# SBUF placement of the attention key tensors (`kl`, its view `kg`, and `kh`) within the attention scope

A Trainium2 kernel in raw Bass, reviewed for correctness before it was run.

## The reference

~~~python
import math
import jax, jax.numpy as jnp
from jax import lax
import numpy as np
D_MODEL = 1024
BATCH = 1
SEQ = 1024
DEPTH = 1
DEC_BATCH = 1
DEC_SEQ = 32
PAST_LEN = 512
CHUNK = 64
N_HEADS = 16
N_KV_HEADS = 4
HEAD_DIM = 64
GROUP = N_HEADS // N_KV_HEADS
ROT_DIM = HEAD_DIM // 4
ROPE_THETA = 500000.0
WINDOW = 128
WIN_CHUNKS = WINDOW // CHUNK
ATTN_SCALE = HEAD_DIM ** -0.5
LRU_WIDTH = D_MODEL
LRU_BLOCKS = 16
LRU_BLOCK_DIM = LRU_WIDTH // LRU_BLOCKS
LRU_C = 8.0
CONV_W = 4
D_FF = -(-8 * D_MODEL // (3 * 256)) * 256
Q_W = N_HEADS * HEAD_DIM
KV_W = N_KV_HEADS * HEAD_DIM
N_IN = Q_W + 2 * KV_W + 2 * LRU_WIDTH + 2 * D_MODEL
IN_SPLITS = (Q_W, Q_W + KV_W, Q_W + 2 * KV_W, Q_W + 2 * KV_W + LRU_WIDTH, Q_W + 2 * KV_W + 2 * LRU_WIDTH)
RMS_EPS = 1e-6
NEG_INF = -1e30
kernel_name = "hybrid_swa_sink_rglru_streaming_step"
def rms_norm(x, g):
    x32 = x.astype(jnp.float32)
    y = x32 * lax.rsqrt(jnp.mean(x32 * x32, axis=-1, keepdims=True) + RMS_EPS)
    return (y * g.astype(jnp.float32)).astype(x.dtype)
def partial_rope(x, positions):
    freqs = ROPE_THETA ** (-jnp.arange(0, ROT_DIM, 2, dtype=jnp.float32) / ROT_DIM)
    ang = positions.astype(jnp.float32)[:, None] * freqs[None, :]
    cos = jnp.cos(ang)[None, :, None, :]
    sin = jnp.sin(ang)[None, :, None, :]
    xr = x[..., :ROT_DIM].astype(jnp.float32)
    x1, x2 = xr[..., : ROT_DIM // 2], xr[..., ROT_DIM // 2:]
    rot = jnp.concatenate([x1 * cos - x2 * sin, x2 * cos + x1 * sin], axis=-1)
    return jnp.concatenate([rot.astype(x.dtype), x[..., ROT_DIM:]], axis=-1)
def sink_attend(q, k, v, mask, sinks):
    s = jnp.einsum('bnqkgd,bnskd->bnkgqs', q, k).astype(jnp.float32) * ATTN_SCALE
    s = jnp.where(mask[None, :, None, None, :, :], s, NEG_INF)
    sink = sinks.astype(jnp.float32).reshape(N_KV_HEADS, GROUP)[:, :, None, None]
    m = jnp.maximum(jnp.max(s, axis=-1, keepdims=True), sink)
    p = jnp.exp(s - m)
    den = jnp.sum(p, axis=-1, keepdims=True) + jnp.exp(sink - m)
    p = (p / den).astype(v.dtype)
    return jnp.einsum('bnkgqs,bnskd->bnqkgd', p, v)
def shift_chunks(xb, j):
    if j == 0:
        return xb
    return jnp.concatenate([jnp.zeros_like(xb[:, :j]), xb[:, :-j]], axis=1)
def banded_window_attention(q, k, v, sinks):
    B, T = q.shape[:2]
    nc = T // CHUNK
    qb = q.reshape(B, nc, CHUNK, N_KV_HEADS, GROUP, HEAD_DIM)
    kb = k.reshape(B, nc, CHUNK, N_KV_HEADS, HEAD_DIM)
    vb = v.reshape(B, nc, CHUNK, N_KV_HEADS, HEAD_DIM)
    shifts = list(range(WIN_CHUNKS - 1, -1, -1))
    kk = jnp.concatenate([shift_chunks(kb, j) for j in shifts], axis=2)
    vv = jnp.concatenate([shift_chunks(vb, j) for j in shifts], axis=2)
    cidx = jnp.arange(nc)
    mask = jnp.concatenate(
        [jnp.broadcast_to((cidx >= j)[:, None, None], (nc, CHUNK, CHUNK)) for j in shifts], axis=-1)
    o = sink_attend(qb, kk, vv, mask, sinks)
    return o.reshape(B, T, N_HEADS, HEAD_DIM)
def cached_window_attention(q, k, v, k_cache, v_cache, sinks, positions):
    B, T = q.shape[:2]
    kk = jnp.concatenate([k_cache.astype(k.dtype), k], axis=1)
    vv = jnp.concatenate([v_cache.astype(v.dtype), v], axis=1)
    kpos = PAST_LEN - WINDOW + jnp.arange(WINDOW + T)
    qc = positions // CHUNK
    kc = kpos // CHUNK
    mask = (kc[None, :] > qc[:, None] - WIN_CHUNKS) & (kc[None, :] <= qc[:, None])
    o = sink_attend(q.reshape(B, 1, T, N_KV_HEADS, GROUP, HEAD_DIM), kk[:, None], vv[:, None], mask[None], sinks)
    return o.reshape(B, T, N_HEADS, HEAD_DIM), kk[:, -WINDOW:], vv[:, -WINDOW:]
def lin_combine(left, right):
    a1, b1 = left
    a2, b2 = right
    return a1 * a2, a2 * b1 + b2
def rg_lru(xc, h0, w_rg, b_rg, w_ig, b_ig, lru_lambda, stream_start):
    B, T, _ = xc.shape
    xb = xc.reshape(B, T, LRU_BLOCKS, LRU_BLOCK_DIM)
    r = jax.nn.sigmoid((jnp.einsum('btnd,nde->btne', xb, w_rg).reshape(B, T, LRU_WIDTH) + b_rg).astype(jnp.float32))
    i = jax.nn.sigmoid((jnp.einsum('btnd,nde->btne', xb, w_ig).reshape(B, T, LRU_WIDTH) + b_ig).astype(jnp.float32))
    log_a = -LRU_C * r * jax.nn.softplus(-lru_lambda.astype(jnp.float32))
    a = jnp.exp(log_a)
    mult = jnp.sqrt(-jnp.expm1(2.0 * log_a))
    if stream_start:
        mult = mult.at[:, 0].set(1.0)
    b = mult * i * xc.astype(jnp.float32)
    b = b.at[:, 0].add(a[:, 0] * h0.astype(jnp.float32))
    _, h = lax.associative_scan(lin_combine, (a, b), axis=1)
    return h.astype(xc.dtype), h[:, -1].astype(xc.dtype)
def trunk_layer(x, positions, k_cache, v_cache, conv_state, h0, stream_start,
                attn_norm, w_in, q_norm, k_norm, sinks, conv_w, conv_b, w_rg, b_rg, w_ig, b_ig,
                lru_lambda, w_attn_out, w_lru_out, w_o, ffn_norm, w_gate_up, w_down):
    B, T, _ = x.shape
    xn = rms_norm(x, attn_norm)
    z = xn @ w_in
    q, k, v, xl, yg, gl = jnp.split(z, IN_SPLITS, axis=-1)
    q = partial_rope(rms_norm(q.reshape(B, T, N_HEADS, HEAD_DIM), q_norm), positions)
    k = partial_rope(rms_norm(k.reshape(B, T, N_KV_HEADS, HEAD_DIM), k_norm), positions)
    v = v.reshape(B, T, N_KV_HEADS, HEAD_DIM)
    if k_cache is None:
        o = banded_window_attention(q, k, v, sinks)
        k_buf, v_buf = k[:, -WINDOW:], v[:, -WINDOW:]
    else:
        o, k_buf, v_buf = cached_window_attention(q, k, v, k_cache, v_cache, sinks, positions)
    attn_branch = o.reshape(B, T, Q_W) @ w_attn_out
    xp = jnp.concatenate([conv_state.astype(xl.dtype), xl], axis=1)
    xc = conv_b + xp[:, 0:T] * conv_w[0]
    for j in range(1, CONV_W):
        xc = xc + xp[:, j:j + T] * conv_w[j]
    new_conv = xp[:, -(CONV_W - 1):]
    h, h_last = rg_lru(xc, h0, w_rg, b_rg, w_ig, b_ig, lru_lambda, stream_start)
    lru_branch = (h * jax.nn.gelu(yg)) @ w_lru_out
    g_a, g_b = jnp.split(jax.nn.sigmoid(gl), 2, axis=-1)
    x = x + (g_a * attn_branch + g_b * lru_branch) @ w_o
    gate, up = jnp.split(rms_norm(x, ffn_norm) @ w_gate_up, 2, axis=-1)
    x = x + (jax.nn.silu(gate) * up) @ w_down
    return x, k_buf, v_buf, new_conv, h_last
def setup_inputs(seed: int = 0) -> dict:
    key = jax.random.key(seed)
    ks = jax.random.split(key, 26)
    f32 = jnp.float32
    nrm = lambda k, shape, s: jax.random.normal(k, shape, f32) * s
    u = jax.random.uniform(ks[16], (DEPTH, LRU_WIDTH), f32, minval=0.9, maxval=0.999)
    base = u ** (1.0 / LRU_C)
    lru_lambda = jnp.log(base) - jnp.log1p(-base)
    return {
        "x_prompt": nrm(ks[0], (BATCH, SEQ, D_MODEL), 1.0),
        "x_sample": nrm(ks[1], (DEC_BATCH, DEC_SEQ, D_MODEL), 1.0),
        "cache_k": nrm(ks[2], (DEPTH, DEC_BATCH, WINDOW, N_KV_HEADS, HEAD_DIM), 1.0),
        "cache_v": nrm(ks[3], (DEPTH, DEC_BATCH, WINDOW, N_KV_HEADS, HEAD_DIM), 1.0),
        "state_conv": nrm(ks[4], (DEPTH, DEC_BATCH, CONV_W - 1, LRU_WIDTH), 1.0),
        "state_lru": nrm(ks[5], (DEPTH, DEC_BATCH, LRU_WIDTH), 0.5),
        "attn_norm": 1.0 + nrm(ks[6], (DEPTH, D_MODEL), 0.05),
        "w_in": nrm(ks[7], (DEPTH, D_MODEL, N_IN), D_MODEL ** -0.5),
        "q_norm": 1.0 + nrm(ks[8], (DEPTH, HEAD_DIM), 0.05),
        "k_norm": 1.0 + nrm(ks[9], (DEPTH, HEAD_DIM), 0.05),
        "sinks": nrm(ks[10], (DEPTH, N_HEADS), 0.5),
        "conv_w": nrm(ks[11], (DEPTH, CONV_W, LRU_WIDTH), CONV_W ** -0.5),
        "conv_b": nrm(ks[12], (DEPTH, LRU_WIDTH), 0.01),
        "w_rg": nrm(ks[13], (DEPTH, LRU_BLOCKS, LRU_BLOCK_DIM, LRU_BLOCK_DIM), LRU_BLOCK_DIM ** -0.5),
        "b_rg": nrm(ks[14], (DEPTH, LRU_WIDTH), 0.01),
        "w_ig": nrm(ks[15], (DEPTH, LRU_BLOCKS, LRU_BLOCK_DIM, LRU_BLOCK_DIM), LRU_BLOCK_DIM ** -0.5),
        "b_ig": nrm(ks[17], (DEPTH, LRU_WIDTH), 0.01),
        "lru_lambda": lru_lambda,
        "w_attn_out": nrm(ks[18], (DEPTH, Q_W, D_MODEL), Q_W ** -0.5),
        "w_lru_out": nrm(ks[19], (DEPTH, LRU_WIDTH, D_MODEL), LRU_WIDTH ** -0.5),
        "w_o": nrm(ks[20], (DEPTH, D_MODEL, D_MODEL), D_MODEL ** -0.5),
        "ffn_norm": 1.0 + nrm(ks[21], (DEPTH, D_MODEL), 0.05),
        "w_gate_up": nrm(ks[22], (DEPTH, D_MODEL, 2 * D_FF), D_MODEL ** -0.5),
        "w_down": nrm(ks[23], (DEPTH, D_FF, D_MODEL), D_FF ** -0.5),
    }
def reference(x_prompt, x_sample, cache_k, cache_v, state_conv, state_lru,
              attn_norm, w_in, q_norm, k_norm, sinks, conv_w, conv_b, w_rg, b_rg, w_ig, b_ig,
              lru_lambda, w_attn_out, w_lru_out, w_o, ffn_norm, w_gate_up, w_down):
    Bp, Tp, _ = x_prompt.shape
    Bs, Ts, _ = x_sample.shape
    pos_p = jnp.arange(Tp)
    pos_s = PAST_LEN + jnp.arange(Ts)
    conv0 = jnp.zeros((Bp, CONV_W - 1, LRU_WIDTH), x_prompt.dtype)
    h0 = jnp.zeros((Bp, LRU_WIDTH), x_prompt.dtype)
    xp, xs = x_prompt, x_sample
    kp_l, vp_l, cp_l, hp_l = [], [], [], []
    ks_l, vs_l, cs_l, hs_l = [], [], [], []
    for l in range(DEPTH):
        w = (attn_norm[l], w_in[l], q_norm[l], k_norm[l], sinks[l], conv_w[l], conv_b[l], w_rg[l], b_rg[l],
             w_ig[l], b_ig[l], lru_lambda[l], w_attn_out[l], w_lru_out[l], w_o[l], ffn_norm[l],
             w_gate_up[l], w_down[l])
        xp, kb, vb, cb, hb = trunk_layer(xp, pos_p, None, None, conv0, h0, True, *w)
        kp_l.append(kb); vp_l.append(vb); cp_l.append(cb); hp_l.append(hb)
        xs, kb, vb, cb, hb = trunk_layer(xs, pos_s, cache_k[l], cache_v[l], state_conv[l], state_lru[l], False, *w)
        ks_l.append(kb); vs_l.append(vb); cs_l.append(cb); hs_l.append(hb)
    return (xp, xs,
            jnp.stack(kp_l), jnp.stack(vp_l), jnp.stack(cp_l), jnp.stack(hp_l),
            jnp.stack(ks_l), jnp.stack(vs_l), jnp.stack(cs_l), jnp.stack(hs_l))
_drawn_inputs = setup_inputs
def setup_inputs(seed=0):
    import zlib
    import numpy as np
    out = dict(_drawn_inputs(seed))
    spreads = {}
    factors = {'q_norm': 8.0, 'sinks': 64.0, 'b_rg': 23.002, 'b_ig': 8.0}
    for name, (base, spread) in spreads.items():
        noise = np.random.default_rng([zlib.crc32(name.encode()), seed]).standard_normal(out[name].shape)
        drawn = base * np.exp(spread * noise) if base else spread * noise
        out[name] = __import__('jax').numpy.asarray(drawn.astype(out[name].dtype))
    for name, factor in factors.items():
        out[name] = (out[name] * factor).astype(out[name].dtype)
    return out
~~~

## The kernel before

This version failed with a data race:

~~~text
RaceCondition: Single-core race (core 0)
WRITE(t2raw) without proper synchronization with prior op WRITE(ot) which is DVE instruction #951, but this WRITE is only synchronized with DVE instructions through #950.
Prior Instruction I-18754 : DVE TensorCopy wait:S[attended]>=68 out=[dt.float32@ot_set+3136:[[4224, 128], [1056, 2], [1, 32]]] in=[dt.float32@bank6_set:[[512, 128], [1, 64]]]  update:S[o_copied]++1
Current Instruction I-18758 : DVE TensorTensor wait:S[x_sums]>=1 out=[dt.float32@t2raw_set:[[2112, 128], [1, 2112]]] in=[dt.float32@acc_set+4752:[[8448, 128], [1056, 4], [1, 528]], dt.float32@acc_set+528:[[8448, 128], [1056, 4], [1, 528]]] op=AluOpType.subtract  update:S[x_sums]++1
~~~

Parts that the change does not touch are left out, as marked.

~~~python
import math
from contextlib import ExitStack
import numpy as np
import concourse.bass as bass
from concourse import mybir
D = 1024
SEQ, DEC = 1024, 32
T = SEQ + DEC
PAST = 512
CHUNK, WINDOW, HD, KVH = 64, 128, 64, 4
ROT, THETA = HD // 4, 500000.0
FF = 2816
EPS = 1e-6
P = 128
KC = D // P
NB = 3
BW = T // NB
CONV = 4
XPW = T + 2 * (CONV - 1)
SX0, SX1 = SEQ + CONV - 1, SEQ + 2 * (CONV - 1)
GROUPS = KVH
FFI = FF // P // 2
UW = 1024
KV_CACHED = CHUNK
KW = SEQ + KV_CACHED + DEC
AU = SEQ // CHUNK + 1
ASLOTS = AU + 3
SIDE_MM = 4 * 3 * KC * NB
START_MM, SLOT_MM, LATE_MM = 66, 11, 6
RING_A = 4
(V_G1, V_G2, V_W0, V_W1, V_W2, V_W3, V_CB, V_BR, V_BI, V_LAM, V_S0, V_S1, V_S2, V_H0, V_SP, V_NSP) = range(16)
NV_IN, NV = 14, 16
C_ID, C_ONE, C_BLK, C_PERM, C_VEC = 0, P, 2 * P, 3 * P, 4 * P
C_GAIN = C_VEC + KC * NV_IN
C_SINK = C_GAIN + 2
C_END = C_SINK + D // P
HT = 32
# ... lines 38 to 48 left out
        self.at -= per * first
    def leave(self, trips):
        assert self.at == self.entry - self.per * self.first + self.per, "the loop's body advances by `per`"
        self.at, self.reg = self.entry + self.per * trips, None
    def value(self, plus=0):
        return self.at + plus if self.reg is None else self.reg * self.per + (self.at + plus)
class Job:
    def __init__(self, bank, before, after, unit, done):
        self.bank, self.before, self.after, self.unit, self.done = bank, before, after, unit, done
class Plan:
    def __init__(self, job_done, unit_done):
        self.job_done, self.unit_done = job_done, unit_done
        self.uses = [Count() for _ in range(6)]
        self.jobs, self.units, self.bank, self.banks = Count(), Count(), 0, 6
    def ring(self, banks):
        self.bank, self.banks = 0, banks
    def take(self, last=False):
        b = self.bank
        self.bank = (b + 1) % self.banks
        u = self.uses[b]
        if last:
            done = (self.unit_done, self.units.value(1))
        else:
            done = (self.job_done, self.jobs.value(1))
        job = Job(b, u.value(), u.value(1), self.units.value(), done)
        u.add()
        (self.units if last else self.jobs).add()
        return job
def step_mm(i):
    return START_MM + SLOT_MM * i + LATE_MM * (i >= 2)
L_FRONT = 6
FRONT_UNITS = (0, 1, 2, 4, 3, 5)
V_FIRST = 4
JOBS_L = 4 * NB + 4 * NB
KG_DMAS, VG_DMAS = 16 * 4, 16 * 5
PAIR_ROWS = ROT // 2
TURNED = (13, 14, 17, 20, 23)
V_PAIR = 12
A_UNIT, B_UNIT, Q_UNIT = (46, 47, 50, 53, 56, 59, 62, 65), 38, (36, 48, 54, 60)
EARLY = [(8 * _g - 2 if _g else 0) + u for _g in range(GROUPS) for u in FRONT_UNITS] + [30, 31, 34, 35, 36, 37]
SIDE_UNIT = len(EARLY)
for _g in range(GROUPS):
    EARLY += [A_UNIT[2 * _g], B_UNIT + 2 * _g, B_UNIT + 2 * _g + 1, A_UNIT[2 * _g + 1]]
    EARLY += [Q_UNIT[_g + 1], Q_UNIT[_g + 1] + 1] if _g < GROUPS - 1 else []
EARLY_N = len(EARLY)
WLO_UNITS, WAO_UNITS = (12, 20, 28, 32), (51, 57, 63, 66)
WO_UNIT, FF_UNIT = 68, 68 + KC
HALF = T // 2
QB = HALF // 2
KQ = 4
SLOTS = 4
PRODUCTS = 7
F_TILES = FF // P
LRU_OUT, ATTN_OUT, OUT, GATE_UP, DOWN = 0, 1, 2, 3, 4
DOWN_ROWS = (4, 4, 3)
PHASES = DOWN + len(DOWN_ROWS)
PAIRS = (KC // 2, KC // 2, KC // 2, F_TILES) + (KC // 2,) * len(DOWN_ROWS)
PHASE_FIRST = tuple(sum(PAIRS[:t]) for t in range(PHASES + 1))
N_PAIRS = PHASE_FIRST[PHASES]
PLAIN = PHASE_FIRST[GATE_UP]
PLAIN_ORDER = ((0, 0, 0), (0, 0, 1), (0, 1, 1), (0, 1, 0), (1, 0, 1), (1, 1, 1), (1, 0, 0), (1, 1, 0))
PLAIN_BANKS = {(0, 0): 2, (1, 1): 0, (0, 1): 4, (1, 0): 6}
FP32 = ((0, 1, 2, 3, 4, 5, 6), (2, 3, 4, 5, 6), (2, 3, 4, 5, 6), (0, 2, 3, 4, 5, 6)) + ((2, 3, 4, 5, 6),) * 3
X_FIRST = tuple(f + (f == PLAIN) for f in PHASE_FIRST[:PHASES])
BANKS = ((0, 1), (4, 5), (2, 3), (6, 7), (0, 1), (4, 5), (6, 7))
LOWS = ((0, 1, 2, 3, 4, 5, 6),) * 3 + ((1, 0, 2, 3, 4, 5, 6),) + ((0, 1, 2, 3, 4, 5, 6),) * 3
HIGHS = ((0, 1, 2, 4, 5, 3, 6), (0, 1, 4, 5, 2, 3, 6), (0, 1, 2, 5, 4, 3, 6), (1, 0, 5, 2, 3, 4, 6)) + ((0, 1, 4, 5, 2, 3, 6),) * 3
MERGED_LRU = 3 * PAIRS[LRU_OUT]
X_LOADED = {ATTN_OUT: 32, DOWN: 64, DOWN + 1: 96, DOWN + 2: 128}
def phase_of(p):
    return max(t for t in range(PHASES) if PHASE_FIRST[t] <= p)
def by_rows(t):
    return t in (LRU_OUT, ATTN_OUT) or t >= DOWN
def chunks_of(t):
    return DOWN_ROWS[t - DOWN] if t >= DOWN else KQ
def products_of(p):
    return len(PLAIN_ORDER) if p == PLAIN else PRODUCTS
def in_fp32(p, r):
    t = phase_of(p)
    return p == PLAIN or p == X_FIRST[t] and r in FP32[t]
SPLIT = [(p, r) for p in range(N_PAIRS) for r in range(products_of(p)) if not in_fp32(p, r)]
SPLIT_AT = {pr: i for i, pr in enumerate(SPLIT)}
ENDED = [sum(2 * products_of(q) for q in range(p)) for p in range(N_PAIRS + 1)]
SPLITS = [sum(q < p for q, _ in SPLIT) for p in range(N_PAIRS + 1)]
def ended(p, r, n=1):
    return ENDED[p] + 2 * r + n + 1
def nth(p):
    return p - (p > PLAIN)
def nth_low(t, k):
    return PRODUCTS * t + LOWS[t].index(k) + 1
def nth_high(t, k):
    return PRODUCTS * t + HIGHS[t].index(k) + 1
def two_loads(t):
    return t in (LRU_OUT, ATTN_OUT, PHASES - 1)
def loads(p):
    return 16 * sum(1 + two_loads(phase_of(q)) for q in range(p % 2, p + 1, 2))
def res_loads(p):
    def bufs(q):
        t = phase_of(q)
        return {LRU_OUT: (q % 2,), ATTN_OUT: (0, 1), OUT: (int(q == PHASE_FIRST[OUT] + 1),), GATE_UP: ()}.get(t, ((q - PHASE_FIRST[DOWN]) % 2,))
    return {b: 16 * sum(b in bufs(q) for q in range(p + 1)) for b in bufs(p)}
def w_high_after():
    at = {(0, 3): SPLIT[:SLOTS]}
    for s in range(SLOTS, len(SPLIT)):
        p, r = SPLIT[s - SLOTS]
        made, k = SPLIT[s]
        first = made - 1
        if first in X_FIRST[1:]:
            if k in (1, 2, 3):
                p, r = first, k + 2
            elif k == 0 and first == X_FIRST[GATE_UP]:
                p, r = first, 0
        at.setdefault((p, r), []).append(SPLIT[s])
    return at
def squares_at(p, r):
    i = p - PHASE_FIRST[OUT]
    if i < 2:
        return ()
    if r < 2:
        return tuple((PHASE_FIRST[OUT] + 2 * i - 4, 2 * r + k) for k in range(2))
    return ((PHASE_FIRST[OUT] + 2 * i - 3, r - 3),) if r > 2 else ()
def x_high_after():
    at = {(0, 0): [(LRU_OUT, 2)], (0, 1): [(LRU_OUT, 4), (LRU_OUT, 5)], (0, 2): [(LRU_OUT, 3)], (0, 4): [(LRU_OUT, 6)]}
    for t in range(1, PHASES):
        f = X_FIRST[t]
        if t == GATE_UP:
            order = {(f, 0): (5, 2), (f, 1): (3,), (f, 2): (4,), (f, 4): (6,)}
        elif t == OUT:
            order = {(f - 1, 0): (0,), (f - 1, 1): (1,), (f, 0): (2, 5), (f, 1): (4, 3), (f, 4): (6,)}
        else:
            order = {(f - 1, 0): (0,), (f - 1, 1): (1,), (f - 1, 4): (4,), (f - 1, 5): (5,),
                     (f, 0): (2,), (f, 1): (3,), (f, 4): (6,)}
        for pr, ks in order.items():
            at.setdefault(pr, []).extend((t, k) for k in ks)
    return at
def down_unit(i, half):
    return FF_UNIT + (8 + 6 * i if i < FFI - 1 else 64) + half
def build(nc, small_in, x_in, cs_in, w_in, kc_in, vc_in, y_out, kp_out, vp_out, ks_out, vs_out, tail_out):
    f32, f32r = mybir.dt.float32, mybir.dt.float32r
    ALU, ACT, AX = mybir.AluOpType, mybir.ActivationFunctionType, mybir.AxisListType
    kt_dram = nc.dram_tensor("kt_scratch", [KVH * HD, KW], f32, kind="Internal").ap()
    v_dram = nc.dram_tensor("v_scratch", [T, KVH * HD], f32, kind="Internal").ap()
    mb_dram = nc.dram_tensor("mb_scratch", [KC, P, T], f32, kind="Internal").ap()
    ta_dram = nc.dram_tensor("ta_scratch", [KC, P, T], f32, kind="Internal").ap()
    tb_dram = nc.dram_tensor("tb_scratch", [KC, P, T], f32, kind="Internal").ap()
    o_dram = nc.dram_tensor("o_scratch", [KC, P, T], f32, kind="Internal").ap()
    x1_dram = nc.dram_tensor("x1_scratch", [KC, P, T], f32, kind="Internal").ap()
    h_dram = nc.dram_tensor("h_scratch", [F_TILES, P, T], f32, kind="Internal").ap()
    def blk(n):
        return slice(n * BW, (n + 1) * BW)
    def turned(rows):
        return rows.rearrange("(a s b) t -> s a b t", s=2, b=PAIR_ROWS)
    ctx = ExitStack()
    with ctx:
        def tensor(stack, name, shape, dt=f32):
            return stack.enter_context(nc.sbuf_tensor(name, shape, dt))
        def sem(name):
            return ctx.enter_context(nc.semaphore(name))
        vt = tensor(ctx, "vt", [P, KC, NV])
        small1 = tensor(ctx, "small1", [P, C_BLK])
        acc = tensor(ctx, "acc", [P, KC, T])
        early = ExitStack()
        small2 = tensor(early, "small2", [P, C_END - C_VEC])
        heads = tensor(early, "heads", [P, P])
        gains = tensor(early, "gains", [P, 2])
        nsink = tensor(early, "nsink", [P, D // P])
        wraw = tensor(early, "wraw", [P, 2, UW])
        wh = tensor(early, "wh", [P, 2, UW], f32r)
        wl = tensor(early, "wl", [P, 2, UW], f32r)
        acth = tensor(early, "acth", [P, KC, T], f32r)
        actl = tensor(early, "actl", [P, KC, T], f32r)
        qstd = tensor(early, "qstd", [P, 2, BW])
        rt1 = tensor(early, "rt1", [P, BW])
        rt2 = tensor(early, "rt2", [P, BW])
        ident = small1[:, C_ID:C_ID + P]
        ones = small1[:, C_ONE:C_ONE + P]
        vec_in = small2[:, 0:C_GAIN - C_VEC].rearrange("p (c k) -> p c k", k=NV_IN)
        sink = small2[:, C_SINK - C_VEC:C_END - C_VEC]
        with ExitStack() as s:
            xsq = tensor(s, "xsq", [P, NB, KC, BW])
            xstd = tensor(s, "xstd", [P, NB, BW])
            x32 = tensor(s, "x32", [P, 4, BW])
            spt = tensor(s, "spt", [P, 6, KC])
            xsum = tensor(s, "xsum", [P, 4, BW])
            wg = tensor(s, "wg", [P, 2, UW])
        with ExitStack() as s:
            xch = tensor(s, "xch", [P, 2, T], f32r)
            xcl = tensor(s, "xcl", [P, 2, T], f32r)
            vg = tensor(s, "vg", [P, 2, NV])
            xp = tensor(s, "xp", [P, 2, XPW])
            xc = tensor(s, "xc", [P, 2, T])
            ti = tensor(s, "ti", [P, 2, T])
            aa = tensor(s, "aa", [P, 2, T])
            gel = tensor(s, "gel", [P, 2, T])
            tail = tensor(s, "tail", [P, KC, 8])
            vst = tensor(s, "vst", [P, 4, KVH * HD])
        with ExitStack() as s:
            cs = tensor(s, "cs", [P, 2, T])
            qsb = tensor(s, "qsb", [P, 2, BW])
            pt = tensor(s, "pt", [P, 2, 2 * P])
            kl = tensor(s, "kl", [P, 2, KW], f32r)
            kg = kl[:, :, :].bitcast(f32)
            kh = tensor(s, "kh", [P, 2, KW], f32r)
            vgr = tensor(s, "vgr", [P, AU, HD])
            with ExitStack() as raw:
                qt = tensor(raw, "qt", [P, 2 * T])
            ql = tensor(s, "ql", [P, 2 * T], f32r)
            qh = tensor(s, "qh", [P, 2 * T], f32r)
            with ExitStack() as keys:
                kst = tensor(keys, "kst", [P, 2, BW])
                qsq = tensor(keys, "qsq", [P, 2, BW])
            tg = tensor(s, "tg", [P, 3, BW])
            pr = tensor(s, "pr", [P, 3, 2, P])
            ot = tensor(s, "ot", [P, 2, 2, T])
            snk = tensor(s, "snk", [P, 2, 2])
            sm = tensor(s, "sm", [P, 3, 6, 2])
            qroot = tensor(s, "qroot", [P, AU, 2])
            qinv = tensor(s, "qinv", [P, 2, AU, 2])
        early.close()
        wsh, wsl, xh, xl = [], [], [], []
        for j in range(SLOTS):
            wsh.append(tensor(ctx, f"wsh{j}", [P, KQ * P], f32r))
            wsl.append(tensor(ctx, f"wsl{j}", [P, KQ * P], f32r))
        def x_slot(k):
            xh.append(tensor(ctx, f"xh{k}", [P, KQ, HALF], f32r))
            xl.append(tensor(ctx, f"xl{k}", [P, KQ, HALF], f32r))
        for k in range(4):
            x_slot(k)
        praw1 = tensor(ctx, "praw1", [P, 2 * UW])
        wsum = tensor(ctx, "wsum", [P, 2, KQ * P])
        praw0 = tensor(ctx, "praw0", [P, 2 * UW])
        praw = (praw0, praw1)
        spare = tensor(ctx, "spare", [P, 8 * QB])
        ev = tensor(ctx, "ev", [P, 12, QB])
        for k in range(4, 6):
            x_slot(k)
        xh.append(tensor(ctx, "xh6", [P, KQ, HALF], f32r))
        with ExitStack() as raw:
            t2raw = tensor(raw, "t2raw", [P, KQ, HALF])
        xl.append(tensor(ctx, "xl6", [P, KQ, HALF], f32r))
        bank = [ctx.enter_context(nc.psum_tensor(f"bank{i}", [P, 512], f32)) for i in range(8)]
        aux0, aux1 = bank[6], bank[7]
        sbank = bank[RING_A:RING_A + 2]
        ssum = spare[:, 0:T]
        x1sq = spare[:, T:T + 3 * QB].rearrange("p (n t) -> p n t", t=QB)
        def qsquares(g):
            return ot[:, g % 2, :, :].rearrange("p i t -> p (i t)")
        def by_unit(a, n, i):
            return a[:, 2 * n * BW:2 * (n + 1) * BW].rearrange("p (b i t) -> p b i t", i=2, t=HT)[:, :, i, :]
        def toks(h):
            return slice(h * HALF, (h + 1) * HALF)
        def piece(h, n):
            return slice(h * HALF + n * QB, h * HALF + (n + 1) * QB)
        def quarter(t, r, c):
            nc_ = chunks_of(t)
            return acc[:, r * nc_:(r + 1) * nc_, toks(c)]
        def t2_of(t):
            return t2raw[:, :, :] if t == LRU_OUT else quarter(t, 0, 1)
        def x_part(t, k):
            if k in (2, 6):
                return t2_of(t)
            return quarter(t, *{0: (0, 0), 1: (0, 1), 3: (0, 0), 4: (1, 0), 5: (1, 1)}[k])
        def w_quarter(p, m, k):
            if not by_rows(phase_of(p)):
                c0 = m * UW + k * UW // 2
                return praw[p % 2][:, c0:c0 + UW // 2].rearrange("p (c n) -> p c n", n=P)
            rows = praw[p % 2][:, :].rearrange("p (i m c n) -> p i m c n", m=2, c=2, n=P)
            return rows[:, 0:chunks_of(phase_of(p)), m, k, :]
        def w_sum_of(p, i):
            return wsum[:, i, 0:chunks_of(phase_of(p)) * P].rearrange("p (c n) -> p c n", n=P)
        def w_part(p, r):
            return (w_quarter(p, 0, 0), w_sum_of(p, 0), w_sum_of(p, 1), w_quarter(p, 1, 0),
                    w_quarter(p, 0, 1), w_sum_of(p, 1), w_quarter(p, 1, 1))[r]
        def w_slot(slots, p, r):
            return slots[SPLIT_AT[p, r] % SLOTS][:, 0:chunks_of(phase_of(p)) * P].rearrange("p (c n) -> p c n", n=P)
        def u2(par, n=None):
            return ev[:, 4 * par:4 * par + 2, :] if n is None else ev[:, 4 * par + n, :]
        def u4(par, n=None):
            return ev[:, 4 * par + 2:4 * par + 4, :] if n is None else ev[:, 4 * par + 2 + n, :]
        def gate(i, n=None):
            return ev[:, 8 + 2 * i:10 + 2 * i, :] if n is None else ev[:, 8 + 2 * i + n, :]
        def flat(a):
            return a.rearrange("p n t -> p (n t)")
        res = (ev[:, 4:12, :].rearrange("p (m q) t -> p m (q t)", m=2),
               spare[:, :].rearrange("p (m t) -> p m t", m=2))
        small_in_s, x_in_s = sem("small_loaded"), [sem(f"x_loaded{n}") for n in range(NB)]
        x_half_s = sem("x_loaded0_second_half")
        raw_loaded = [sem(f"weights_loaded{i}") for i in range(2)]
        split_done, unit_done, job_done = sem("weights_split"), sem("unit_done"), sem("job_done")
        free = [sem(f"bank_free{i}") for i in range(6)]
        vec_done, sp_act = sem("vectors_done"), sem("softplus_exp")
        xsq_done, xchunk_done, xss_done, xstd_done, xrec_done = sem("x_squared"), sem("x_chunk_sums"), sem("x_sumsq"), sem("x_std"), sem("x_rstd")
        xrow_done, x32_done, xh_done, xlp_done = sem("x_rstd_copied"), sem("x_normed"), sem("x_high"), sem("x_low")
        zero_done = sem("sums_zeroed")
        vg_done, pad_done, conv_done, tail_done = sem("lru_vectors"), sem("conv_pads"), sem("conv_taps"), sem("tails")
        xch_done, xcl_done, a_done, tau_done = sem("conv_high"), sem("conv_low"), sem("lru_a"), sem("lru_tau")
        ix_done, aa_done, msq_done, mult_done = sem("lru_gated_x"), sem("lru_a_squared"), sem("lru_mult_squared"), sem("lru_mult")
        one_done, b_done, h_done, prod_done = sem("lru_first_mult"), sem("lru_b"), sem("lru_h"), sem("lru_product")
        v_stored, kv_stored, cs_loaded = [sem(f"v_stored{i}") for i in range(4)], sem("kv_stored"), sem("rope_loaded")
        ss_done, copied, std_done = sem("k_sumsq"), sem("qk_copied"), sem("k_std")
        sin_done, cos_done, rsum_done, rrec_done, rope_done = (
            sem("rope_sin"), sem("rope_cos"), sem("rope_sum"), sem("k_rstd"), sem("rope_done"))
        heads_done, gains_loaded = sem("head_columns"), sem("gains_loaded")
        qss_done, qroot_done, qinv_done = sem("q_sumsq"), sem("q_root"), sem("q_inverse")
        k_stored = [sem(f"k_stored{i}") for i in range(2)]
        mb_stored, merged, gated_done = [sem(f"mb_stored{i}") for i in range(2)], sem("merged"), sem("attn_gated")
        kvg_loaded, kz_done = sem("kv_group_loaded"), sem("key_zeros")
        snk_done = sem("sinks_done")
        s_done, t_done, o_done = sem("scores_done"), sem("probs_transposed"), sem("attended")
        mx_done, nm0_done, nm_done = sem("row_max"), sem("neg_max"), sem("sink_less_max")
        exp_done, den_done, rc_done, p_done = sem("exp_done"), sem("denominator"), sem("denominator_inverse"), sem("probs_done")
        pt_done, ot_done = sem("probs_t_copied"), sem("o_copied")
        ot_stored = [sem(f"o_stored{i}") for i in range(2)]
        t_stored = [sem(f"gates_stored{i}") for i in range(NB)]
        praw_in = [sem(f"pair_weights_loaded{i}") for i in range(2)]
        wsum_done, whi_done, wlo_done = sem("weight_sums"), sem("weight_high"), sem("weight_low")
        mm_done, xsum_done, xhi_done = sem("product_done"), sem("x_sums"), sem("x_part_high")
        xlo_done, xs_in = sem("x_part_low"), sem("hidden_loaded")
        s1_done, u2_done, u4_done = sem("first_product_copied"), sem("u2_done"), sem("u4_done")
        c11_done, c12_done, c21_done, c22_done = sem("c11_done"), sem("c12_done"), sem("c21_done"), sem("c22_done")
        res_in = [sem(f"rows_loaded{i}") for i in range(2)]
        v_done, x1_stored, acc_copied = sem("residual_added"), sem("x1_stored"), sem("first_rows_copied")
        wg01_done, wg_done, plain_done, plain_silu = [sem(f"first_weights_scaled{i}") for i in range(2)], sem("weights_scaled"), sem("plain_scaled"), sem("plain_silu")
        x1sq_done, ssum_done = sem("x1_squared"), sem("x1_sumsq")
        ssall_done, std2_done, rstd2_done, n2_done = sem("x1_sumsq_all"), sem("x1_std"), sem("x1_rstd"), sem("n2_done")
        silu_done, h0_done, h1_done = sem("silu_done"), sem("hidden_first_half"), sem("hidden_second_half")
        h_stored, part_stored = [sem(f"hidden_stored{i}") for i in range(2)], [sem(f"part_stored{i}") for i in range(2)]
        kg_loaded, khigh_done, klow_done = sem("group_keys"), sem("group_keys_high"), sem("group_keys_low")
        qhigh_done, qlow_done = sem("queries_high"), sem("queries_low")
        stored = sem("outputs_stored")
        block = ctx.enter_context(nc.Block())
        def wait(eng, s, value):
            if isinstance(value, int):
                if value > 0:
                    eng.wait_ge(s, value)
            else:
                v = eng.to_reg(value) if eng is nc.gpsimd else eng.snap(value)
                eng.wait_ge(small_in_s, 32)
                eng.wait_ge(s, v)
        @block.gpsimd
        def _(pool):
            def turn(half):
                return half.rearrange("p (c a s b) -> p s c a b", c=4, s=2, b=PAIR_ROWS)
            def straight(half):
                return half.rearrange("p (c s a b) -> p s c a b", c=4, s=2, b=PAIR_ROWS)
            def split(i, u, first, turned=False):
                wait(pool, raw_loaded[u], 16 * i + 16)
                if not first:
                    wait(pool, unit_done, 2 * i + u - 1)
                for half in range(2):
                    c = slice(half * UW // 2, (half + 1) * UW // 2)
                    if i < V_PAIR and i % 3 == 2:
                        c = slice(half * P, (half + 1) * P)
                    raw, high, low = wraw[:, u, c], wh[:, u, c], wl[:, u, c]
                    if turned:
                        raw, high, low = turn(raw), straight(high), straight(low)
                    nc.gpsimd.tensor_scalar(high, raw, 1.0, 0.0, ALU.mult, ALU.add).then_inc(split_done, 1)
                    wait(pool, split_done, 8 * i + 4 * u + 2 * half - 7)
                    nc.gpsimd.tensor_tensor(low, raw, high.bitcast(f32), ALU.subtract).then_inc(split_done, 1)
            def x_low(n):
                for c in range(KC):
                    pool.wait_ge(xh_done, n * KC + c + 1)
                    nc.gpsimd.tensor_tensor(actl[:, c, blk(n)], x32[:, c % 4, :], acth[:, c, blk(n)].bitcast(f32),
                                            ALU.subtract).then_inc(xlp_done, 1)
            split(1, 0, True)
            x_low(0)
            split(1, 1, True)
            x_low(1)
            x_low(2)
            def q_low(g, k):
                wait(pool, qhigh_done, 6 * g + k + 1)
                nc.gpsimd.tensor_tensor(by_unit(ql, k % NB, k // NB), by_unit(qt, k % NB, k // NB),
                                        by_unit(qh, k % NB, k // NB).bitcast(f32), ALU.subtract).then_inc(qlow_done, 1)
            def k_low(g):
                wait(pool, khigh_done, g + 1)
                nc.gpsimd.tensor_tensor(kl[:, :, :], kg[:, :, :], kh[:, :, :].bitcast(f32), ALU.subtract).then_inc(klow_done, 1)
            for i in range(2, EARLY_N // 2):
                for u in range(2):
                    split(i, u, False, i in TURNED)
                    g, first = divmod(2 * i + u - SIDE_UNIT, 6)
                    if g >= 0 and first == 0:
                        for k in range(3):
                            q_low(g, k)
                        k_low(g)
                        for k in range(3, 6):
                            q_low(g, k)
            def w_sum(p, i):
                q = p - 1 - (p - 1 == PLAIN)
                if i == 0:
                    pool.wait_ge(praw_in[p % 2], loads(p))
                    if p == 0:
                        pool.wait_ge(unit_done, EARLY_N)
                    elif in_fp32(q, 1):
                        pool.wait_ge(mm_done, ended(q, 1))
                    a, b, op = w_quarter(p, 1, 0), w_quarter(p, 1, 1), ALU.add
                elif i == 1:
                    pool.wait_ge(wsum_done, 4 * nth(p) + 1)
                    if p and in_fp32(q, 5):
                        pool.wait_ge(mm_done, ended(q, 5))
                    elif p:
                        pool.wait_ge(wlo_done, SPLIT_AT[q, 5] + 1)
                    a, b, op = w_sum_of(p, 0), w_quarter(p, 0, 0), ALU.subtract
                elif i == 2:
                    pool.wait_ge(wsum_done, 4 * nth(p) + 1)
                    a, b, op = w_quarter(p, 0, 0), w_quarter(p, 1, 0), ALU.subtract
                else:
                    if in_fp32(p, 2):
                        pool.wait_ge(mm_done, ended(p, 2))
                    else:
                        pool.wait_ge(wlo_done, SPLIT_AT[p, 2] + 1)
                    a, b, op = w_quarter(p, 0, 1), w_sum_of(p, 1), ALU.subtract
                dst = (w_sum_of(p, 0), w_sum_of(p, 1), w_quarter(p, 1, 0), w_sum_of(p, 1))[i]
                nc.gpsimd.tensor_tensor(dst, a, b, op).then_inc(wsum_done, 1)
            def w_low(p, r):
                pool.wait_ge(whi_done, SPLIT_AT[p, r] + 1)
                nc.gpsimd.tensor_tensor(w_slot(wsl, p, r), w_part(p, r), w_slot(wsh, p, r).bitcast(f32), ALU.subtract)\
                    .then_inc(wlo_done, 1)
            for p in range(N_PAIRS):
                if p == PLAIN:
# ... lines 468 to 480 left out
        def _(pe):
# ... lines 482 to 614 left out
            def attention_step(g, i):
# ... lines 616 to 626 left out
                if i < AU:
# ... lines 628 to 632 left out
                    rows, keys = slice(2 * q0, 2 * (q0 + q)), slice(k0, k0 + k)
                    mm(out, qh[:, rows], kh[:, :, keys], start=True, stop=False)
                    mm(out, qh[:, rows], kl[:, :, keys], start=False, stop=False)
                    mm(out, ql[:, rows], kh[:, :, keys], start=False, stop=True).then_inc(s_done, 1)
                if 0 <= i - 3 < AU:
                    q, k, _ = unit_shape(i - 3)
# ... lines 639 to 733 left out
            def plain_pair(p):
                last = 2 * PLAIN
                pe.wait_ge(wg_done, KC)
                for r, (kh, m, h) in enumerate(PLAIN_ORDER):
                    if r == 0:
                        pe.wait_ge(acc_copied, 2)
# ... lines 740 to 749 left out
                    for n in range(2):
                        out = bank[PLAIN_BANKS[m, h] + n][:, 0:QB]
                        for k in range(KQ):
                            i = mm(out, w_quarter(p, m, kh)[:, k, :], acc[:, KQ * kh + k, piece(h, n)],
                                   start=kh == 0 and k == 0, stop=kh == 1 and k == KQ - 1, skip_group_check=True)
                        i.then_inc(mm_done, 1)
            for b in range(RING_A):
# ... lines 757 to 766 left out
        def _(act):
# ... lines 768 to 908 left out
            def store_k(k):
# ... lines 910 to 913 left out
                else:
                    a = SEQ - n * BW
                    act.dma_start(kt_dram[rows, n * BW:SEQ], kst[:, slot, 0:a]).then_inc(k_stored[slot], 16)
                    act.dma_start(kt_dram[rows, SEQ + KV_CACHED:KW], kst[:, slot, a:BW]).then_inc(k_stored[slot], 16)
                    for j in range(2):
                        half = slice(j * HD, (j + 1) * HD)
# ... lines 920 to 922 left out
            def load_group(g, part):
                cols = bass.ds(g * HD, HD)
                lower = v_dram[0:SEQ - CHUNK, cols].rearrange("(u p) d -> p u d", p=CHUNK)
                upper = v_dram[CHUNK:SEQ, cols].rearrange("(u p) d -> p u d", p=CHUNK)
                keys = [(kg[j * HD + h * HD // 2:j * HD + (h + 1) * HD // 2, h, :],
                         kt_dram[bass.ds(g // 2 * P + j * HD + g % 2 * HD // 2, HD // 2), :]) for h in range(2) for j in range(2)]
                values = [(vgr[0:CHUNK, 1:AU - 1, :], lower),
# ... lines 930 to 939 left out
            def k_high(g):
                wait(act, kg_loaded, KG_DMAS * (g + 1))
                wait(act, s_done, AU * g)
                f(kh[:, :, :], kg[:, :, :], ACT.Copy).then_inc(khigh_done, 1)
            qgain, kgain = gains[:, 0:1], gains[:, 1:2]
            for j in range(12):
# ... lines 946 to 1150 left out
        def _(dve):
            plan = Plan(job_done, unit_done)
            V = nc.vector
# ... lines 1154 to 1329 left out
            for j in range(4):
                rows = slice(j * HD // 2, (j + 1) * HD // 2)
                V.memset(heads[rows, :].rearrange("p (s h n) -> p h s n", s=2, h=2)[:, j % 2], 1.0).then_inc(heads_done, 1)
            V.memset(kg[:, :, :], 0.0).then_inc(kz_done, 1)
            dve.wait_ge(cs_loaded, 32)
            for k in range(6):
# ... lines 1336 to 1425 left out
            def rstd2(j):
                dve.wait_ge(std2_done, j + 1)
                V.reciprocal(ssum[:, piece(j // 2, j % 2)], ssum[:, piece(j // 2, j % 2)]).then_inc(rstd2_done, 1)
            def n2(kh, h):
                dve.wait_ge(rstd2_done, 2 * h + 2)
                dve.wait_ge(mm_done, ended(PLAIN, ((3, 2), (7, 5))[kh][h]))
                for c in range(KQ * kh, KQ * kh + KQ):
                    dve.wait_ge(x1_stored, 16 * (c // 2 + 1))
                    stt(acc[:, c, toks(h)], acc[:, c, toks(h)], vt[:, c, V_G2:V_G2 + 1], ssum[:, toks(h)],
# ... lines 1435 to 1888 left out
def rope_tables():
# ... lines 1890 to 1893 left out
    cos[:ROT], sin[:ROT] = np.tile(np.cos(ang), (2, 1)), np.tile(np.sin(ang), (2, 1))
    return np.stack([np.tile(cos, (2, 1)), np.tile(sin, (2, 1))], 1)
# ... lines 1896 to 1904 left out
def kernel(**inputs):
# ... lines 1906 to 1911 left out
    sinks = np.tile(np.repeat(a["sinks"][0].reshape(GROUPS, 2, 2).transpose(1, 0, 2).reshape(2, 8), HT, 0), (2, 1))
    gains = np.stack([np.tile(a["q_norm"][0], 2), np.tile(a["k_norm"][0], 2)], 1)
# ... lines 1914 to 1925 left out
    args = [nc.dram_tensor(f"in_{k}", v.shape, mybir.dt.float32, kind="ExternalInput").ap() for k, v in arrays.items()]
    args += [nc.dram_tensor(f"out_{k}", s, mybir.dt.float32, kind="ExternalOutput").ap() for k, s in outs.items()]
# ... lines 1928 to 1937 left out
~~~

## The change

The attention scope and the late Strassen-style phases share SBUF by stack allocation, and the first `t2raw` write landed on the last bytes of `ot`. The change allocates `kl`/`kg` and `kh` at the end of the attention scope. `t2raw` and `xh6` then fall on key tensors that the PE has finished reading by the time attention has ended, and `ot` moves down. No instruction or semaphore changes.

~~~diff
--- before.py
+++ after.py
@@ -245,11 +245,8 @@
         with ExitStack() as s:
             cs = tensor(s, "cs", [P, 2, T])
             qsb = tensor(s, "qsb", [P, 2, BW])
             pt = tensor(s, "pt", [P, 2, 2 * P])
-            kl = tensor(s, "kl", [P, 2, KW], f32r)
-            kg = kl[:, :, :].bitcast(f32)
-            kh = tensor(s, "kh", [P, 2, KW], f32r)
             vgr = tensor(s, "vgr", [P, AU, HD])
             with ExitStack() as raw:
                 qt = tensor(raw, "qt", [P, 2 * T])
             ql = tensor(s, "ql", [P, 2 * T], f32r)
@@ -263,8 +260,11 @@
             snk = tensor(s, "snk", [P, 2, 2])
             sm = tensor(s, "sm", [P, 3, 6, 2])
             qroot = tensor(s, "qroot", [P, AU, 2])
             qinv = tensor(s, "qinv", [P, 2, AU, 2])
+            kl = tensor(s, "kl", [P, 2, KW], f32r)
+            kg = kl[:, :, :].bitcast(f32)
+            kh = tensor(s, "kh", [P, 2, KW], f32r)
         early.close()
         wsh, wsl, xh, xl = [], [], [], []
         for j in range(SLOTS):
             wsh.append(tensor(ctx, f"wsh{j}", [P, KQ * P], f32r))
~~~

## The check

The check is the build for the chip, then a run in the instruction-level simulator with its race detector on. The run must end, and the outputs must be finite and agree with the reference within bounds. The ways it can end:

A. it passes
B. a data race: two accesses to the same memory (SBUF, PSUM or DRAM) that nothing orders, a PSUM bank conflict among them
C. a semaphore race: a wait that different increments can meet, or an increment or clear that is not ordered with a wait and can change what the wait sees
D. deadlock or hang: instructions wait on each other for ever, whether the build finds the cycle, the simulator stops, or the run times out
E. NaN or inf turns up in an output or on the way
F. wrong values: finite, but they differ from the reference by more than the check allows
G. a read of memory that was never written or still holds another tile's data, or an access out of bounds
H. the build refuses the kernel: no space, an operand or instruction that the hardware rules do not allow, or a check of the builder such as low-precision accumulation
I. the chip stops the program with an error

## The review, before the run

Only addresses move, so the review is an alias map. Offsets are in fp32 words per partition, without alignment padding.

**Base.** `vt`+`small1`+`acc` = 128+256+8448 = 8832. The `early` tensors end at 33540. All three inner scopes start there, so they alias one another.

**Space.** The attention scope still ends at 52850 and the late tensors at 52896 (211,584 bytes). The Trainium skill's SBUF page gives about 208 KiB usable (212,992 bytes), so it fits.

**The reported race.**
- Before: `ot` was 48484..52708 and `t2raw` is 50784..52896, which matches the message.
- After: `ot` is 44004..48228, `kl` 48370..50610, `kh` 50610..52850.
- `t2raw` now covers only `kh`, apart from unused words above 52850.
- The last `kh` readers are the score matmuls in `attention_step`. DVE has already waited `attended >= 68` (4 groups × `AU` 17), and those PE instructions come after the scores. This pair is closed.

**Late tensors.**
- `xh6` (48672..50784) covers `kl`/`kh`, which PE last reads before any product of the late phases. Safe.
- `xl4`, `xh5` and `xl5` (42336..48672) now cover `ot`. Their writers must follow the `ot_stored` DMAs.
- Previously `ot` met only the end of `xl5`, then `xh6` and `t2raw`/`xl6`. The waits are in hidden lines, and `x_high_after` makes parts 4 and 5 early, at `(0, 1)`. This stays open.

**LRU scope against attention scope.** The LRU scope is `xch` 33540, `xcl` 35652, `vg` 37764, `xp` 37796, `xc` 39920, `ti` 42032, `aa` 44144, `gel` 46256, `tail` 48368..48432, `vst` 48432..49456.
- `qt`/`ql` and `qh` now cover `xp`, `xc` and a little of `ti`. These die no later than the `aa`/`gel` they covered before. Likely safe.
- `kst` and `qsq` now cover `ti` instead of `gel`, which the final product reads. Likely safe.
- `qsquares(0)` now covers `ti`/`aa`. It follows six K jobs through the two-slot `qsb`, which should order it after DVE's LRU work.
- `vgr` now covers `xcl`, `vg` and `xp`. PE has finished with `xcl` by then. The late `vg` read for the initial state is a small doubt.
- `kl`/`kg` used to cover `xcl`, `vg` and `xp`, whose use was over once DVE had finished the LRU. It now covers nearly all of `tail` and all of `vst`.

**Least trusted place:** `V.memset(kg[:, :, :], 0.0).then_inc(kz_done, 1)`. It writes 48370..50610 on DVE.
- `vst` is the staging buffer for V. V is pair 12 (`V_PAIR = 12`), between the last LRU pair and the K pair 13. Its rows leave by DMA under `v_stored[0..3]`.
- The nine token blocks use four slots. Slot-reuse waits alone leave the last four stores unobserved.
- `tail` also leaves by DMA.
- The memset stands directly after the `heads` memsets, with no wait between them, and before `dve.wait_ge(cs_loaded, 32)`.
- At the old address it needed no ordering against `v_stored` or the tail store, and the diff adds none.
- The natural place to wait for V is the `v_dram` load in `load_group`. That load is on ACT and too late to order this memset.
- `qsquares(0)` over `vst` was evidently ordered in the old version, but that write comes after K. It says nothing about DVE at the memset.
- If DVE evacuates V itself, the final DMA reads still need `v_stored`. If ACT does, the copies are unordered with the memset as well.
- Only a wait in the hidden DVE lines before `heads` that covers these stores, directly or through another engine, would save it.

**Other checks.**
- Shapes, dtypes and the `kg` bitcast are unchanged.
- Every increment and wait count is unchanged, so a new deadlock or semaphore race is improbable.
- `kg` is still zeroed and loaded before use, and `kh` and `kl` are written whole, so there is no new uninitialised read.
- Numerics are unchanged.

A 24%, B 69%, C 1%, D 1%, E 1%, F 2%, G 1%, H 1%, I 0%

Forecast: B

## The result

The version failed with a data race.

~~~text
RaceCondition: Single-core race (core 0)
WRITE(kl) without proper synchronization with prior op READ(vst) that updates v_stored0 to 32, but this WRITE only waited on v_stored0 >= 0. The prior op is SDMA packets on HWDGE queue of Activation (qActDynamicHW) engines 0,1,2,3,4,5,6,7,8,9,10,11,12,13,14,15 (#4 on engine 0).
Prior Instruction I-14274 : ACT DMACopy wait:S[bank_free4]>=17 out=[dt.float32@v_scratch_set+131072:[[256, 128], [1, 256]]] in=[dt.float32@vst_set:[[1024, 128], [1, 256]]] queue=qActDynamicHW mode=Copy oob_is_err=True cce_op=AluOpType.bypass single_packet=False ant_dge_precooked=True  update:S[v_stored0]+=16
Current Instruction I-17408 : DVE Memset out=[dt.float32@kl_set:[[2240, 128], [1, 2240]]] mode=Const constant=0  update:S[key_zeros]++1
~~~

## The repair

A later version passed the same check. Against the failing version:

~~~diff
--- before.py
+++ after.py
@@ -419,18 +419,25 @@
                 wait(pool, qhigh_done, 6 * g + k + 1)
                 nc.gpsimd.tensor_tensor(by_unit(ql, k % NB, k // NB), by_unit(qt, k % NB, k // NB),
                                         by_unit(qh, k % NB, k // NB).bitcast(f32), ALU.subtract).then_inc(qlow_done, 1)
             def k_low(g):
                 wait(pool, khigh_done, g + 1)
                 nc.gpsimd.tensor_tensor(kl[:, :, :], kg[:, :, :], kh[:, :, :].bitcast(f32), ALU.subtract).then_inc(klow_done, 1)
             for i in range(2, EARLY_N // 2):
                 for u in range(2):
                     split(i, u, False, i in TURNED)
+                    if 2 * i + u == SIDE_UNIT - 2:
+                        pool.wait_ge(prod_done, KC)
+                        pool.wait_ge(v_stored[0], 16 * 3)
+                        for j in range(1, 4):
+                            pool.wait_ge(v_stored[j], 16 * 2)
+                        pool.wait_ge(stored, 16 * 3)
+                        nc.gpsimd.memset(kg[:, :, :], 0.0).then_inc(kz_done, 1)
                     g, first = divmod(2 * i + u - SIDE_UNIT, 6)
                     if g >= 0 and first == 0:
                         for k in range(3):
                             q_low(g, k)
                         k_low(g)
                         for k in range(3, 6):
                             q_low(g, k)
             def w_sum(p, i):
                 q = p - 1 - (p - 1 == PLAIN)
@@ -1324,19 +1331,18 @@
                     V.reciprocal(qinv[rows, 0, units, :], qroot[rows, units, :]).then_inc(qinv_done, 1)
                 for j, (rows, units) in enumerate(((slice(0, P), slice(0, AU - 1)), (slice(0, 2 * DEC), slice(AU - 1, AU)))):
                     dve.wait_ge(qinv_done, 4 * g + j + 1)
                     V.tensor_scalar(qinv[rows, 1, units, :], qinv[rows, 0, units, :], -1.0, None, ALU.mult).then_inc(qinv_done, 1)
             V.memset(heads[:, :], 0.0).then_inc(heads_done, 1)
             dve.wait_ge(heads_done, 1)
             for j in range(4):
                 rows = slice(j * HD // 2, (j + 1) * HD // 2)
                 V.memset(heads[rows, :].rearrange("p (s h n) -> p h s n", s=2, h=2)[:, j % 2], 1.0).then_inc(heads_done, 1)
-            V.memset(kg[:, :, :], 0.0).then_inc(kz_done, 1)
             dve.wait_ge(cs_loaded, 32)
             for k in range(6):
                 rope_k(k)
             for k in range(5):
                 rope_q(6, k)
             def attention_step(g, i):
                 n0 = g * AU
                 new, old = i < AU, 0 <= i - 1 < AU
                 if old:
~~~

## Which parts matter

Each of these was run through the same check:

- only the part of the repair at lines 428 to 428 (from `g, first = divmod(2 * i + u - SIDE_UNIT, 6)`) of the failing version: failed with a data race, as before
- only the part of the repair at lines 1333 to 1333 (from `V.memset(kg[:, :, :], 0.0).then_inc(kz_done, 1)`) of the failing version: deadlocked ("DeadlockException: Deadlock detected! / simulate(): machine quiescent with 10 timeline(s) still parked — deadlock: /   core 0 I-14395: parked on SemWait { wait: SyncWait { sync_type: semaphore, id: 170, ant_name: Some("key_zeros"), wait_mode: sem_ge_imm, wait_value: Some(1), wait_reg: None }, receive_overhead_ns: 4 }")

## Why

**Cause.** The change moves `kl = tensor(s, "kl", [P, 2, KW], f32r)`, together with its view `kg`, to the end of the attention scope. That scope and the LRU scope are stacked at the same base, so a new place in one means a new set of neighbours from the other.

Counted in fp32 words per partition, without padding:

- In the LRU scope `tail` is 48368..48432 and `vst` is 48432..49456.
- In the attention scope `qinv` now ends at 48370, so `kl` is 48370..50610. It covers all of `vst` and nearly all of `tail`.
- Before the change `kl` was 36868..39108, over parts of `xcl`, `vg` and `xp`. It did not touch `vst`.

`V.memset(kg[:, :, :], 0.0).then_inc(kz_done, 1)` clears the whole of `kl` on DVE. It follows the `heads` memsets directly, and the tool prints it with no wait at all. Nothing in the change adds one.

**The message.** The prior op is a DMA on ACT's queue that reads slot 0 of `vst` and writes `v_scratch` at element 131072. With 256 columns that is row 512, so it is 128-row block 4. Four slots put blocks 0, 4 and 8 on slot 0, so this is the slot's second store and takes `v_stored0` to 32. DVE's knowledge of that semaphore is `>= 0`, that is, none. The memset may therefore overwrite V rows that the DMA is still reading. The earlier race on `t2raw` no longer appears in the message.

**The repair.** It leaves the new layout alone and has two parts.

- A block in Pool's loop, at unit `SIDE_UNIT - 2`, waits and then does the memset there. `SIDE_UNIT` is 30, so it runs after `split` with `i = 14`, `u = 0`. That is two units before `k_low(0)`, which was Pool's first write of `kl` in the failing version.
- The DVE memset is removed.

The waits on `v_stored` match the stores exactly. The 1056 tokens make nine blocks, three on slot 0 (`16 * 3`) and two on each other slot (`16 * 2`). When they are met, every V store to `v_dram` has finished reading `vst`. This is a cure, not a silencing: the wait is on the completion of the very DMAs that conflicted. The passing run also covers the new overlap of `ot` with the late slots, since the placement is unchanged.

**What the part runs decide.** With only the Pool block, the run still ends in a data race, as before, because the unordered DVE memset is still there. With only the removal, an instruction stays parked on `key_zeros` for the value 1, because nothing increments it any more. The two parts are needed together, and neither is incidental.

**Not settled.**

- No run separates the waits inside the block. `v_stored[0]` answers the printed message, and slots 1 to 3 lie under `kl` too.
- `stored` at `16 * 3` probably covers the store of `tail`, perhaps with other output stores. The lines that increment it are not printed.
- What `prod_done` adds is not shown.
- Nor is it shown whether the move to Pool was necessary. The same waits placed before the DVE memset might do, at the price of holding DVE there; this was not run.
- Why the checker named block 4's store rather than another is not shown.

## On a chip

Yes, if the timing is unlucky: zeros could go out as V rows, giving wrong attention output without an error. If the copies that fill `vst` are unordered with the memset too, which is not shown, V rows could also land in `kg` after it was cleared. This rests on the addresses and on the Trainium skill's "DMA: Bandwidth & Descriptors" page, which makes the full completion count the sign that a DMA has finished. No chip run is shown.

## The review in hindsight

The forecast was right, and so was the place. Two steps decided it. The alias map put `kl` over "nearly all of `tail` and all of `vst`". The review then saw that the memset "stands directly after the `heads` memsets, with no wait between them" and that "the diff adds none".

One detail can be sharpened. "Slot-reuse waits alone leave the last four stores unobserved" holds for the engine that makes those waits, and the review left open whether that is DVE. The store reported is block 4's, the fifth of nine, and DVE had seen `v_stored0` only at 0. A wait made for slot reuse covers such a store for the DVE memset only if DVE makes it or is ordered after that wait.

On the open doubts about `xl4`, `xh5` and `xl5` over `ot`, the LRU overlaps and `qsquares(0)`, the repaired run, which keeps the same addresses, reported no race; its added waits may order some of those pairs.

## What to carry to other kernels

When a tensor moves within scopes that share memory, redo the alias map for every tensor that shifted, not just for the pair named in the last race. For the first write to each part of a moved tensor, list what now lies under it and find the wait that covers each earlier reader and writer there, stores by DMA included; do the same for what is later written over the moved tensor. For a ring of staging slots, wait for the full count on every slot's semaphore: here 48 on one and 32 on the other three. If a write that signals a semaphore moves to another engine, remove the old write and keep the increment, for each half alone failed here.
